# A change to a kernel

A Trainium2 kernel in Tile. Each change is traced through the code before it is run; then its result is given, and at the end why.

## The inputs

From the reference program:

~~~python
D_MODEL = 2048
BATCH = 1
SEQ = 256
DEPTH = 1
DEC_BATCH = 8
DEC_SEQ = 4
PAST_LEN = 2048
PAGE_SIZE = 128
D_RNN = D_MODEL // 2
RNN_BLOCKS = 16
RNN_BW = D_RNN // RNN_BLOCKS
CONV_W = 4
LRU_C = 8.0
D_GMLP = D_MODEL // 2
CHUNK = 128
GMLP_GROUPS = 8
GMLP_GW = D_GMLP // GMLP_GROUPS
D_FF = 5632
ALPHA = (2.0 * DEPTH) ** 0.25
BETA = (8.0 * DEPTH) ** -0.25
LN_EPS = 1e-5
N_MOD = 9
IN_COLS = 2 * D_RNN + 2 * D_GMLP + 2 * D_MODEL
kernel_name = "hybrid_rglru_chunkgmlp_macaron_decode_step"
_drawn_inputs = setup_inputs
def setup_inputs(seed: int = 0) -> dict:
    key = jax.random.key(seed)
    ks = jax.random.split(key, 32)
    f32 = jnp.float32
    L = DEPTH
    def nrm(k, shape, scale):
        return jax.random.normal(k, shape, f32) * scale
    a8 = jax.random.uniform(ks[20], (L, D_RNN), f32, 0.9, 0.999)
    a = a8 ** (1.0 / LRU_C)
    lam = jnp.log(a) - jnp.log1p(-a)
    return {
        'x_prompt': nrm(ks[0], (BATCH, SEQ, D_MODEL), 1.0),
        'x_sample': nrm(ks[1], (DEC_BATCH, DEC_SEQ, D_MODEL), 1.0),
        'state_conv': nrm(ks[2], (L, DEC_BATCH, CONV_W - 1, D_RNN), 1.0),
        'state_h': nrm(ks[3], (L, DEC_BATCH, D_RNN), 0.5),
        'c_prompt': nrm(ks[4], (BATCH, D_MODEL), 1.0),
        'c_sample': nrm(ks[5], (DEC_BATCH, D_MODEL), 1.0),
        'w_ada': nrm(ks[6], (L, D_MODEL, N_MOD * D_MODEL), 0.5 * D_MODEL ** -0.5),
        'b_ada': nrm(ks[7], (L, N_MOD * D_MODEL), 0.02),
        'ffn1_w_gu': nrm(ks[8], (L, D_MODEL, 2 * D_FF), D_MODEL ** -0.5),
        'ffn1_w_down': nrm(ks[9], (L, D_FF, D_MODEL), BETA * D_FF ** -0.5),
        'ffn2_w_gu': nrm(ks[10], (L, D_MODEL, 2 * D_FF), D_MODEL ** -0.5),
        'ffn2_w_down': nrm(ks[11], (L, D_FF, D_MODEL), BETA * D_FF ** -0.5),
        'w_in': nrm(ks[12], (L, D_MODEL, IN_COLS), D_MODEL ** -0.5),
        'conv_w': nrm(ks[13], (L, CONV_W, D_RNN), CONV_W ** -0.5),
        'conv_b': nrm(ks[14], (L, D_RNN), 0.02),
        'lru_wa': nrm(ks[15], (L, RNN_BLOCKS, RNN_BW, RNN_BW), RNN_BW ** -0.5),
        'lru_ba': nrm(ks[16], (L, D_RNN), 0.02),
        'lru_wx': nrm(ks[17], (L, RNN_BLOCKS, RNN_BW, RNN_BW), RNN_BW ** -0.5),
        'lru_bx': nrm(ks[18], (L, D_RNN), 0.02),
        'lru_lambda': lam,
        'gmlp_ln_g': 1.0 + nrm(ks[21], (L, D_GMLP), 0.02),
        'gmlp_ln_b': nrm(ks[22], (L, D_GMLP), 0.02),
        'gmlp_ws': nrm(ks[23], (L, GMLP_GROUPS, CHUNK, CHUNK), CHUNK ** -0.5),
        'gmlp_bs': 1.0 + nrm(ks[24], (L, GMLP_GROUPS, CHUNK), 0.1),
        'w_pa': nrm(ks[25], (L, D_RNN, D_MODEL), D_RNN ** -0.5),
        'w_pb': nrm(ks[26], (L, D_GMLP, D_MODEL), D_GMLP ** -0.5),
        'w_out': nrm(ks[27], (L, D_MODEL, D_MODEL), BETA * D_MODEL ** -0.5),
        'ln_g': 1.0 + nrm(ks[28], (L, 3, D_MODEL), 0.02),
        'ln_b': nrm(ks[29], (L, 3, D_MODEL), 0.02),
    }
def setup_inputs(seed=0):
    import zlib
    import numpy as np
    out = dict(_drawn_inputs(seed))
    spreads = {}
    factors = {'lru_ba': 8.0, 'lru_bx': 7.461, 'gmlp_ln_g': 2.747, 'gmlp_ln_b': 2.827, 'gmlp_bs': 6.547}
    for name, (base, spread) in spreads.items():
        noise = np.random.default_rng([zlib.crc32(name.encode()), seed]).standard_normal(out[name].shape)
        drawn = base * np.exp(spread * noise) if base else spread * noise
        out[name] = __import__('jax').numpy.asarray(drawn.astype(out[name].dtype))
    for name, factor in factors.items():
        out[name] = (out[name] * factor).astype(out[name].dtype)
    return out
~~~

## The kernel

This version passes the check below. Parts that the changes do not touch are left out, as marked.

~~~python
from contextlib import ExitStack
import numpy as np
import concourse.bass as bass
import concourse.tile as tile
from concourse import mybir
from concourse._compat import with_exitstack
from concourse.masks import make_identity
F32 = mybir.dt.float32
F32R = mybir.dt.float32r
AF = mybir.ActivationFunctionType
ALU = mybir.AluOpType
P = 128
D = 2048
KD = D // P
SEQ = 256
DB, DS = 8, 4
NS = DB * DS
T = SEQ + NS
DR = 1024
KR = DR // P
DFF = 5632
JF = DFF // P
JH = JF // 2
CW = 4
G = 8
CH = 128
NC = 1 + DB
NM = 9
CB = 8
ALPHA = 2.0 ** 0.25
EPS = 1e-5
LRU_C = 8.0
XP = SEQ + CW - 1
NXP = XP + DB * (DS + CW - 1)
TTS = ((0, 0, P, 0), (P, P, P, 0), (T - P, SEQ, NS, P - NS))
PLACES = ((0, 320), (16, 320), (8, 320))
UP, UO = 320, 16
TP = 320
KFIRST = 3
def gu_order(first):
    order = []
    if first:
        for f, n in Ada.FIRST:
            order += [(k, a) for j in range(JH) for a in (j, JF + j) for k in range(f, f + n)]
    for half in range(1 if first else 0, 2):
        js = list(range(half * JH, (half + 1) * JH))
        groups = [js[:KFIRST]] + [[j] for j in js[KFIRST:]] if half == 0 else [[j] for j in js]
        for g in groups:
            accs = [a for j in g for a in (j, JF + j)]
            if len(g) > 1:
                order += [(k, a) for k in range(KD) for a in accs]
            else:
                order += [(k, a) for a in accs for k in range(KD)]
    return order
def down_order():
    return [(k, o) for half in range(2) for o in range(KD) for k in range(half * JH, (half + 1) * JH)]
XR, GR, GU, GV, GA, GB = 0, KR, 2 * KR, 3 * KR, 4 * KR, 4 * KR + KD
IN_FIRST = [XR, XR + 1, GV, GV + 1, GV + 2, GV + 3]
def in_order():
    rest = [XR + i for i in range(2, KR)] + [GV + i for i in range(4, KR)] + [GR + i for i in range(KR)]
    rest += [GU + i for i in range(KR)]
    for m in range(KD):
        rest += [GA + m, GB + m]
    return [(k, o) for k in range(KD) for o in IN_FIRST] + [(k, o) for o in rest for k in range(KD)]
def ab_order():
    return [(k, o) for m in range(KD) for o in (m, KD + m) for k in range(KR)]
def out_order():
    return [(k, o) for half in range(2) for o in range(KD) for k in range(half * KR, (half + 1) * KR)]
def relay(w, order):
    k, n = w.shape
    v = w.reshape(k // P, P, n // P, P)
    idx = np.array(order)
    b = v[idx[:, 0], :, idx[:, 1], :]
    return np.ascontiguousarray(b.reshape(-1, CB, P, P).transpose(0, 2, 1, 3).reshape(-1, P, CB * P))
def cols(v):
    v = np.asarray(v)
    return np.ascontiguousarray(v.reshape(v.shape[:-1] + (-1, P)).transpose((v.ndim,) + tuple(range(v.ndim - 1)) + (v.ndim - 1,)))
class Ada:
    FIRST = ((0, 1), (1, 2), (3, 3), (6, 4), (10, 6))
    VECTORS = (2, 3, 4, 5, 6, 7, 8)
    def __init__(self, k):
        self.k = k
        self.pieces, self.vectors = 0, -1
        self.steps = self.run()
    @classmethod
    def groups(cls):
        out = []
        for f, n in cls.FIRST:
            if n < 3:
                out.append([[(0, f, n), (1, f, n)]])
            else:
                w = n if n < 5 else n // 2
                out.append([[(v, f + i, w)] for v in range(2) for i in range(0, n, w)])
        return out + [[[(v, 4 * j, 4)] for j in range(4)] for v in cls.VECTORS]
    @classmethod
    def units(cls, groups):
        ks = 4 // len(groups)
        return [[(i * ks + q, g) for g in range(len(groups)) for q in range(ks)] for i in range(KD // ks)]
    @classmethod
    def layout(cls, w):
        w = w.reshape(KD, P, NM * KD, P)
        out = {}
        for n, groups in enumerate(cls.groups()):
            cut = [np.concatenate([w[:, :, v * KD + t:v * KD + t + m] for v, t, m in g], axis=2) for g in groups]
            units = [np.stack([cut[g][k].reshape(P, -1) for k, g in u], axis=1) for u in cls.units(groups)]
            per = 512 // units[0].shape[2]
            out[f"w_ada{n}"] = np.stack([np.concatenate(units[i:i + per], axis=1) for i in range(0, len(units), per)])
        return out
    def product(self, n, groups):
        k, nc = self.k, self.k.nc
        dram = k.I[f"w_ada{n}"]
        units = self.units(groups)
        width = dram.shape[3]
        per = 512 // width
        ps = k.aux.tile([P, 512], F32, tag="aux", name=f"ada{n}")
        raws, done = {}, 0
        while done < len(units):
            m = min(k.batch if n else 1, len(units) - done)
            for i in range(done, done + m):
                if i % per == 0:
                    raws[i // per] = raw = k.stage(f"wa{n}_{i}", 4 * per, width)
                    for h in range(per):
                        nc.sync.dma_start(raw[:, 4 * h:4 * h + 4, :], dram[i // per][:, 4 * h:4 * h + 4, :])
            if n == 0:
                k.warm((14, 2, 3, 2)[done])
            for q, i in enumerate(reversed(range(done, done + m))):
                for j, (kk, _) in enumerate(units[i]):
                    mm = nc.tensor.matmul(ps[32 * j:32 * j + 32, :width], k.cT[:, kk, :],
                                          raws[i // per][:, 4 * (i % per) + j, :],
                                          start=(done + q == 0), stop=(done + q == len(units) - 1))
                    if k.pin:
                        k.tc.keep_in_program_order(mm)
            done += m
            if done < len(units):
                yield m
        sb = k.tmp.tile([P, 512], F32, tag="adas", name=f"adas{n}", bufs=1)
        nc.scalar.copy(sb[:, :width], ps[:, :width])
        tp = k.aux.tile([P, 4, 4, 32], F32, tag="aux", name=f"adat{n}")
        for c in range(width // P):
            nc.tensor.transpose(tp[:, c, :, :].rearrange("p j n -> p (j n)"), sb[:, c * P:(c + 1) * P], k.ident)
        if n == 0:
            k.warm(4)
        ks = 4 // len(groups)
        if ks == 4:
            (_, t, t1), (_, _, _) = groups[0]
            mod = k.mod01[:, :, t:t + t1, :]
            bias = k.b_ada[:, :2, t:t + t1].unsqueeze(3).to_broadcast([P, 2, t1, NC])
            parts = tp[:, :2 * t1, :, :NC].rearrange("p (v m) q n -> p v m n q", v=2)
            for v in range(2):
                nc.vector.tensor_reduce(mod[:, v], parts[:, v], mybir.AxisListType.X, ALU.add)
            nc.vector.tensor_tensor(mod, mod, bias, ALU.add)
            return m
        for g, parts in enumerate(groups):
            c = 0
            for v, t, t1 in parts:
                mod = k.mods[v][:, t:t + t1, :]
                for q in range(ks):
                    other = mod if q else k.b_ada[:, v, t:t + t1].unsqueeze(2).to_broadcast([P, t1, NC])
                    nc.vector.tensor_tensor(mod, tp[:, c:c + t1, g * ks + q, :NC], other, ALU.add)
                if v in (2, 8):
                    nc.vector.tensor_scalar(mod, mod, 0.5, None, ALU.mult)
                c += t1
        return m
    def run(self):
        for n, groups in enumerate(self.groups()):
            m = yield from self.product(n, groups)
            if n < len(self.FIRST):
                self.pieces += 1
            else:
                self.vectors = self.VECTORS[n - len(self.FIRST)]
            yield m
    def step(self):
        return next(self.steps, 1)
    def until_piece(self, n):
        while self.pieces < n:
            next(self.steps)
    def until(self, v):
        while self.vectors < v:
            next(self.steps)
class Stream:
    def __init__(self, k, name, dram):
        self.k, self.name, self.dram = k, name, dram
        self.i = self.loaded = 0
        self.parts = []
    def split(self, pin_high=False, pin_low=False):
        k, nc, c = self.k, self.k.nc, self.loaded
        self.loaded += 1
        n = f"{self.name}{c}"
        raw = k.wp.tile([P, CB * P], F32, tag="raw", name=f"r_{n}", bufs=4)
        nc.sync.dma_start(raw, self.dram[c])
        wh = k.wp.tile([P, CB * P], F32R, tag="wh", name=f"h_{n}", bufs=3)
        wl = k.wp.tile([P, CB * P], F32R, tag="wl", name=f"l_{n}", bufs=3)
        i = nc.scalar.copy(wh, raw)
        if pin_high:
            k.tc.keep_in_program_order(i)
        self.parts.append((wh, wl))
        def low():
            i = nc.vector.tensor_tensor(wl, raw, wh.bitcast(F32), ALU.subtract)
            if pin_low:
                k.tc.keep_in_program_order(i)
        return low
    def next(self):
        k = self.k
        b = self.i % CB
        if b == 0:
            k.tick()
            if not self.parts:
                with k.tc.high_priority(offset=k.ahead):
                    self.split(k.ahead < 30)()
            self.wh, self.wl = self.parts.pop(0)
        self.i += 1
        s = slice(b * P, (b + 1) * P)
        return self.wh[:, s], self.wl[:, s]
class Kernel:
    def __init__(self, ctx, tc, I, O):
        self.tc, self.nc = tc, tc.nc
        self.I, self.O = I, O
        pool = lambda **kw: ctx.enter_context(tc.tile_pool(**kw))
        self.const = pool(name="const", bufs=1)
        self.wp = pool(name="wp", bufs=2)
        self.act = pool(name="act", bufs=1)
        self.tmp = pool(name="tmp", bufs=2)
        self.mm = pool(name="mm", bufs=6, space=bass.MemoryType.PSUM)
        self.aux = pool(name="aux", bufs=2, space=bass.MemoryType.PSUM)
        self.n = 0
        self.debt, self.rate = 0.0, 0.0
        self.batch = 2
        self.later = []
        self.pin = False
        self.ada = None
        self.ahead = 0
    def tick(self):
        self.debt += self.rate
        while self.debt >= self.batch:
            self.debt -= self.ada.step()
        if self.later:
            f = self.later.pop(0)
            if f:
                f()
    def warm(self, n):
        ps = self.acc()
        for _ in range(n):
            self.tc.keep_in_program_order(self.nc.tensor.matmul(ps[:, :P], self.ones, self.ones, start=True, stop=True))
    def uid(self):
        self.n += 1
        return self.n
    def acc(self):
        return self.mm.tile([P, 512], F32, tag="mm", name=f"mm{self.uid()}")[:, :T]
    def tt(self, dtype=F32):
        return self.act.tile([P, TP], dtype, tag="t", name=f"t{self.uid()}", bufs=48)[:, :T]
    def place(self, stage):
        first, pitch = PLACES[stage]
        self.us2 = self.u[:, first:first + 2 * KD * pitch].rearrange("p (k h t) -> p k h t", h=2, t=pitch)
    def block(self, ps, st, x, first, last):
        nc = self.nc
        wh, wl = st.next()
        nc.tensor.matmul(ps, wh, x[0], start=first, stop=False)
        nc.tensor.matmul(ps, wh, x[1], start=False, stop=False)
        nc.tensor.matmul(ps, wl, x[0], start=False, stop=last)
    def gemm(self, ps, st, xs):
        for k, x in enumerate(xs):
            self.block(ps, st, x, k == 0, k == len(xs) - 1)
    def gemm_k_outer(self, accs, st, xs):
        for k, x in enumerate(xs):
            for ps in accs:
                self.block(ps, st, x, k == 0, k == len(xs) - 1)
    def split(self, x, new):
        nc = self.nc
        hi = new(F32R)
        lo = new(F32R)
        nc.scalar.copy(hi, x)
        nc.vector.tensor_tensor(lo, x, hi.bitcast(F32), ALU.subtract)
        return hi, lo
    @staticmethod
    def smp(ap):
        return ap.rearrange("p (b t) -> p b t", t=DS)
    @staticmethod
    def per(ap, n=DS):
        return ap.unsqueeze(2).to_broadcast([P, DB, n])
    def modulate(self, z, k, scale, shift):
        nc = self.nc
        u = self.tmp.tile([P, T], F32, tag="w", name=f"u32_{self.uid()}", bufs=4)
        us = self.smp(u[:, SEQ:])
        eng = nc.gpsimd if k else nc.vector
        eng.tensor_tensor(us, self.smp(z[:, SEQ:]), self.per(scale[:, k, 1:]), ALU.mult)
        eng.tensor_tensor(us, us, self.per(shift[:, k, 1:]), ALU.add)
        hi, lo = self.us2[:, k, 0, :T], self.us2[:, k, 1, :T]
        if k == 0:
            nc.scalar.activation(hi[:, :SEQ], z[:, :SEQ], AF.Identity, bias=shift[:, k, 0:1], scale=scale[:, k, 0:1])
            nc.scalar.copy(hi[:, SEQ:], u[:, SEQ:])
        nc.vector.tensor_scalar(u[:, :SEQ], z[:, :SEQ], scale[:, k, 0:1], shift[:, k, 0:1], ALU.mult, ALU.add)
        if k:
            nc.scalar.copy(hi, u)
        nc.vector.tensor_tensor(lo, u, hi.bitcast(F32), ALU.subtract)
        return hi, lo
    def normalise(self, which, scale, shift, mean, rstd, nxt):
        self.place(1 + which)
        nc, y, u = self.nc, self.y, self.us2
        wide = lambda a, n: a.unsqueeze(1).to_broadcast([P, n, a.shape[1]])
        def samples(k, n):
            z = y[:, k:k + n, SEQ:]
            if k:
                nc.vector.tensor_tensor(z, z, wide(mean[1][:, SEQ:], n), ALU.subtract)
                nc.vector.tensor_tensor(z, z, wide(rstd[1][:, SEQ:], n), ALU.mult)
            v = self.tmp.tile([P, KD, NS], F32, tag="adas", name=f"us{which}_{k}", bufs=1)[:, :n, :]
            v4, z4 = (a.rearrange("p k (b t) -> p k b t", t=DS) for a in (v, z))
            per = lambda a: a[:, k:k + n, 1:].unsqueeze(3).to_broadcast([P, n, DB, DS])
            nc.vector.tensor_tensor(v4, z4, per(scale), ALU.mult)
            nc.vector.tensor_tensor(v4, v4, per(shift), ALU.add)
            hi, lo = u[:, k:k + n, 0, SEQ:T], u[:, k:k + n, 1, SEQ:T]
            nc.scalar.copy(hi, v)
            nc.vector.tensor_tensor(lo, v, hi.bitcast(F32), ALU.subtract)
        def prompt(k):
            c = T if k == 0 else SEQ
            z = y[:, k, :c]
            nc.vector.tensor_tensor(z, z, mean[k > 0][:, :c], ALU.subtract)
            nc.vector.tensor_tensor(z, z, rstd[k > 0][:, :c], ALU.mult)
            z = y[:, k, :SEQ]
            v = self.tmp.tile([P, T], F32, tag="w", name=f"v{which}_{k}", bufs=4)[:, :SEQ]
            sc, sh = scale[:, k, 0:1], shift[:, k, 0:1]
            hi, lo = u[:, k, 0, :SEQ], u[:, k, 1, :SEQ]
            if k < 2:
                nc.scalar.activation(hi, z, AF.Identity, bias=sh, scale=sc)
                if k == 0:
                    samples(0, 1)
                nc.vector.tensor_scalar(v, z, sc, sh, ALU.mult, ALU.add)
            else:
                nc.scalar.activation(v, z, AF.Identity, bias=sh, scale=sc)
                nc.scalar.copy(hi, v)
            nc.vector.tensor_tensor(lo, v, hi.bitcast(F32), ALU.subtract)
        groups = {0: 1, 1: 3, 4: KD - 4}
        self.later = [None] * KD
        for k in range(KD):
            if k in groups and k:
                samples(k, groups[k])
            prompt(k)
            if k == 0:
                nxt.split(True, True)()
            self.later.append(lambda k=k: self.ln_residual(k, which))
        return [(u[:, k, 0, :T], u[:, k, 1, :T]) for k in range(KD)]
    def residual(self, o, ps, gate):
        nc = self.nc
        y = self.y
        t = self.tmp.tile([P, NS], F32, tag="rs", name=f"rs{self.uid()}", bufs=2)
        nc.vector.tensor_tensor(self.smp(t), self.smp(ps[:, SEQ:]), self.per(gate[:, o, 1:]), ALU.mult)
        nc.vector.scalar_tensor_tensor(y[:, o, :SEQ], ps[:, :SEQ], gate[:, o, 0:1], y[:, o, :SEQ], ALU.mult, ALU.add)
        nc.vector.tensor_tensor(y[:, o, SEQ:], y[:, o, SEQ:], t, ALU.add)
    def ln_begin(self):
        self.sum, self.sq, self.shift = self.tt(), self.tt(), None
    def ln_stats(self, o):
        nc, y = self.nc, self.y
        add = lambda out, a, b: nc.vector.tensor_tensor(out, a, b, ALU.add)
# ... lines 353 to 363 left out
        for t in (range(5) if o == 4 else (o,)):
# ... lines 365 to 370 left out
            q = self.tmp.tile([P, T], F32, tag="w", name=f"q{self.uid()}", bufs=4)
# ... lines 372 to 374 left out
    def ln_end(self):
        nc = self.nc
        keep = self.tc.keep_in_program_order
        self.pin = True
        self.batch = 2
        self.ada.step()
        self.batch = 1
        mom, mean = (self.acc(), self.acc()), self.acc()
        for ps, x in zip(mom, (self.sum, self.sq)):
            for i, (s, _, _, _) in enumerate(TTS):
                keep(nc.tensor.matmul(ps[:, i:i + 1], x[:, s:s + P], self.ones[:, 0:1], start=True, stop=True))
        keep(nc.tensor.matmul(mean, self.ones, self.sum, start=True, stop=True))
        self.ada.step()
        var = self.tmp.tile([P, 3], F32, tag="mv", name=f"mv{self.uid()}", bufs=2)
        sq = self.tmp.tile([P, 3], F32, tag="msq", name=f"msq{self.uid()}", bufs=2)
        nc.scalar.activation(sq, mom[0][:, :3], AF.Square)
        nc.vector.tensor_tensor(sq, mom[1][:, :3], sq, ALU.subtract)
        nc.vector.tensor_scalar(sq, sq, 0.0, EPS, ALU.max, ALU.add)
        nc.gpsimd.tensor_tensor(var, sq, self.mhalf[:, :3], ALU.pow)
        ps = self.acc()
        for i, (_, d, n, s) in enumerate(TTS):
            keep(nc.tensor.matmul(ps[:, d:d + n], var[:, i:i + 1].to_broadcast([P, P]), self.ident[:, s:s + n],
                                  start=True, stop=True))
        out = []
        for x in (mean, ps):
            sb = self.tmp.tile([P, T], F32, tag="w", name=f"ln{self.uid()}", bufs=4)
            nc.scalar.copy(sb, x)
            out.append((x, sb))
        self.ada.step()
        self.pin, self.batch = False, 4
        return out
    def inv_std(self, mv):
        nc = self.nc
        nc.vector.tensor_scalar(mv[:, :, 1], mv[:, :, 1], EPS, None, ALU.add)
        nc.gpsimd.tensor_tensor(mv[:, :, 1], mv[:, :, 1], self.mhalf[:, :mv.shape[1]], ALU.pow)
    def ln_mod(self, which, sh, sc):
        nc = self.nc
        scale = self.tmp.tile([P, KD, NC], F32, tag="lsc", name=f"lsc{which}", bufs=1)
        shift = self.tmp.tile([P, KD, NC], F32, tag="lsh", name=f"lsh{which}", bufs=1)
        wide = lambda a: a.unsqueeze(2).to_broadcast([P, KD, NC])
        nc.vector.tensor_tensor(scale, self.mods[sc], wide(self.ln_g[:, which, :]), ALU.mult)
        nc.vector.tensor_tensor(shift, self.mods[sc], wide(self.ln_b[:, which, :]), ALU.mult)
        nc.vector.tensor_tensor(shift, shift, self.mods[sh], ALU.add)
        return scale, shift
    def ln_residual(self, o, which):
        i = self.nc.scalar.activation(self.y[:, o, :], self.y[:, o, :], AF.Identity,
                                      bias=self.ln_ab[:, which, o:o + 1], scale=self.ln_ag[:, which, o:o + 1])
        self.tc.keep_in_program_order(i)
    def ffn(self, name, us, gate, after=None):
        nc = self.nc
        gu, dn = self.streams[f"{name}_gu"], self.streams[f"{name}_down"]
        def glu(g, v):
            s = self.tmp.tile([P, T], F32, tag="w", name=f"silu{self.uid()}", bufs=4)
            nc.scalar.activation(s, g, AF.Silu)
            nc.vector.tensor_tensor(s, s, v, ALU.mult)
            return self.split(s, self.tt)
        for half in range(2):
            hs = []
            n = JH
            if half == 1 and name == "f1":
                self.decay()
            if half == 0 and us is None:
                hs = self.first_half(gu, glu)
                us = self.us
                n = 0
            elif half == 0:
                self.batch = 4
                accs = [self.acc() for _ in range(2 * KFIRST)]
                self.gemm_k_outer(accs, gu, us)
                for j in range(KFIRST):
                    hs.append(glu(accs[2 * j], accs[2 * j + 1]))
                n -= KFIRST
            for _ in range(n):
                g = self.acc()
                self.gemm(g, gu, us)
                v = self.acc()
                self.gemm(v, gu, us)
                hs.append(glu(g, v))
            if half == 1:
                self.ln_begin()
            else:
                self.ada.until(8 if name == "f2" else 2)
            for o in range(KD):
                ps = self.acc()
                self.gemm(ps, dn, hs)
                if half == 1 and after and o == KD - 1:
                    with self.tc.high_priority(offset=self.ahead):
                        after.split()()
                        after.split()()
                self.residual(o, ps, gate)
                if half == 1:
                    self.ln_stats(o)
    def first_half(self, gu, glu):
        nc = self.nc
        self.us, hs = [], []
        part = {}
        pieces = Ada.FIRST
        for c, (f, n) in enumerate(pieces):
            self.ada.until_piece(c + 1)
            low = gu.split(True, True) if c == 0 else None
            for k in range(f, f + n):
                self.us.append(self.modulate(self.y[:, k, :], k, self.mods[1], self.mods[0]))
            if low:
                low()
            if c + 1 < len(pieces):
                steps = len(Ada.units(Ada.groups()[c + 1]))
                self.rate = steps / (0.8 * JH * 2 * n / CB)
            else:
                self.rate = 0.22
                self.batch = 4
            for j in range(JH):
                done = []
                for q in range(2):
                    ps = self.acc()
                    self.gemm(ps, gu, self.us[f:f + n])
                    if c == 0:
                        part[j, q] = self.tt()
                        if q == 0:
                            nc.scalar.copy(part[j, q], ps)
                        else:
                            nc.vector.tensor_copy(part[j, q], ps)
                    else:
                        nc.vector.tensor_tensor(part[j, q], part[j, q], ps, ALU.add)
                self.ahead = min(400, self.ahead + 5)
                if j == 1 and c + 1 < len(pieces):
                    f1, n1 = pieces[c + 1]
                    self.tc.keep_in_program_order(nc.sync.dma_start(self.y[:, f1:f1 + n1, :], self.I["x"][:, f1:f1 + n1, :]))
                if c + 1 == len(pieces):
                    hs.append(glu(part[j, 0], part[j, 1]))
        for k in range(KD):
            self.tc.keep_in_program_order(nc.scalar.mul(self.y[:, k, :], self.y[:, k, :], ALPHA))
        self.load_params()
        return hs
    def load_consts(self):
        nc, c, I = self.nc, self.const, self.I
        self.ident = c.tile([P, P], F32, name="ident")
        make_identity(nc, self.ident)
        self.ones = c.tile([P, P], F32, name="ones")
        nc.gpsimd.memset(self.ones, 1.0 / D)
        self.mhalf = c.tile([P, 4], F32, name="mhalf")
        nc.gpsimd.memset(self.mhalf, -0.5)
        self.cT = c.tile([P, KD, 32], F32, name="cT")
        nc.gpsimd.memset(self.cT, 0.0)
        cc = self.tt()[:, :KD * NC].rearrange("p (k n) -> p k n", n=NC)
        nc.sync.dma_start(cc, I["c"])
        nc.scalar.activation(self.cT[:, :, :NC], cc, AF.Silu)
        self.y = self.act.tile([P, KD, T], F32, name="y")
        self.u = self.act.tile([P, 2 * KD * UP + UO], F32R, name="u")
        self.place(0)
        n = Ada.FIRST[0][1]
        nc.scalar.dma_start(self.y[:, :n, :], I["x"][:, :n, :])
        self.b_ada = c.tile([P, NM, KD], F32, name="b_ada")
        nc.scalar.dma_start(self.b_ada, I["b_ada"])
        for v in (1, 4, 7):
            nc.vector.tensor_scalar(self.b_ada[:, v, :], self.b_ada[:, v, :], 1.0, None, ALU.add)
        self.mod01 = c.tile([P, 2, KD, NC], F32, name="mod01")
        self.mods = [self.mod01[:, 0], self.mod01[:, 1]] + [c.tile([P, KD, NC], F32, name=f"mod{v}") for v in range(2, NM)]
    def load_params(self):
        nc, c, I = self.nc, self.const, self.I
        keep = self.tc.keep_in_program_order
        self.ln_g = c.tile([P, 3, KD], F32, name="ln_g")
        keep(nc.gpsimd.dma_start(self.ln_g, I["ln_g"]))
        self.ln_b = c.tile([P, 3, KD], F32, name="ln_b")
        keep(nc.gpsimd.dma_start(self.ln_b, I["ln_b"]))
        self.ln_ag = c.tile([P, 2, KD], F32, name="ln_ag")
        self.ln_ab = c.tile([P, 2, KD], F32, name="ln_ab")
        nc.vector.tensor_scalar(self.ln_ag, self.ln_g[:, :2, :], ALPHA, None, ALU.mult)
        nc.vector.tensor_scalar(self.ln_ab, self.ln_b[:, :2, :], ALPHA, None, ALU.mult)
        self.rp = c.tile([P, 8, KR], F32, name="rp")
        keep(nc.gpsimd.dma_start(self.rp, I["rp"]))
        self.stc = c.tile([P, KR, DB, CW - 1], F32, name="stc")
        keep(nc.gpsimd.dma_start(self.stc, I["state_conv"]))
        self.sth = c.tile([P, KR, DB], F32, name="sth")
        keep(nc.gpsimd.dma_start(self.sth, I["state_h"]))
        self.ncv = c.tile([P, KR, NC, CW - 1], F32, name="ncv")
        self.nh = c.tile([P, KR, NC], F32, name="nh")
    def decay(self):
        nc, c = self.nc, self.const
        lam = self.rp[:, 7, :]
        t = [c.tile([P, KR], F32, name=f"sp{i}") for i in range(4)]
# ... lines 555 to 569 left out
        self.ls = c.tile([P, KR], F32, name="ls")
        self.nls = c.tile([P, KR], F32, name="nls")
        nc.vector.tensor_scalar(self.ls, p, -LRU_C, None, ALU.mult)
        nc.vector.tensor_scalar(self.nls, p, LRU_C, None, ALU.mult)
    def conv(self, i, ps):
        nc = self.nc
        xp = self.tmp.tile([P, NXP], F32, tag="xp", name=f"xp{i}", bufs=2)
        xs = xp[:, XP:].rearrange("p (b t) -> p b t", b=DB)
        nc.gpsimd.memset(xp[:, :CW - 1], 0.0)
        nc.gpsimd.tensor_copy(xs[:, :, :CW - 1], self.stc[:, i])
        nc.scalar.copy(xp[:, CW - 1:XP], ps[:, :SEQ])
        nc.scalar.copy(xs[:, :, CW - 1:], self.smp(ps[:, SEQ:]))
        nc.gpsimd.tensor_copy(self.ncv[:, i, 0, :], xp[:, SEQ:XP])
        nc.gpsimd.tensor_copy(self.ncv[:, i, 1:, :], xs[:, :, DS:])
        xc = self.tt()
        for dst, src in ((xc[:, :SEQ], lambda k: xp[:, k:k + SEQ]), (self.smp(xc[:, SEQ:]), lambda k: xs[:, :, k:k + DS])):
            w = lambda k: self.rp[:, k, i:i + 1]
            nc.vector.tensor_scalar(dst, src(0), w(0), self.rp[:, 4, i:i + 1], ALU.mult, ALU.add)
            for k in range(1, CW):
                nc.vector.scalar_tensor_tensor(dst, src(k), w(k), dst, ALU.mult, ALU.add)
        return xc
    def gates(self, i, xc):
        nc = self.nc
        out = []
        for w, b in ((self.wa, 5), (self.wx, 6)):
            ps = self.aux.tile([P, 512], F32, tag="aux", name=f"gate{self.uid()}")[:, :T]
            mm = nc.tensor.matmul(ps, w[:, i * P:(i + 1) * P], xc, start=True, stop=True)
            self.tc.keep_in_program_order(mm)
            s = self.tt()
            nc.scalar.activation(s, ps, AF.Sigmoid, bias=self.rp[:, b, i:i + 1])
            out.append(s)
        return out
    def lru(self, xcs, rs, igs):
        nc = self.nc
        ths, sqs = [], []
        for i in range(KR):
            th, sq = self.tt(), self.tmp.tile([P, T], F32, tag="w", name=f"sq{i}", bufs=4)
            nc.scalar.activation(th, rs[i], AF.Tanh, scale=self.nls[:, i:i + 1])
            nc.scalar.activation(rs[i], rs[i], AF.Exp, scale=self.ls[:, i:i + 1])
            nc.scalar.activation(sq, rs[i], AF.Square)
            nc.vector.scalar_tensor_tensor(th, sq, 1.0, th, ALU.add, ALU.mult)
            ths.append(th)
        for i in range(KR):
            nc.scalar.activation(ths[i], ths[i], AF.Sqrt)
            nc.gpsimd.memset(ths[i][:, 0:1], 1.0)
        for i in range(KR):
            a, b, m = rs[i], igs[i], ths[i]
            nc.gpsimd.tensor_tensor(b, b, xcs[i], ALU.mult)
            nc.vector.tensor_tensor(b, b, m, ALU.mult)
            a0 = self.smp(a[:, SEQ:])[:, :, 0]
            b0 = self.smp(b[:, SEQ:])[:, :, 0]
            t = self.tmp.tile([P, DB], F32, tag="h0", name=f"h0_{i}", bufs=2)
            nc.gpsimd.tensor_tensor(t, a0, self.sth[:, i], ALU.mult)
            nc.gpsimd.memset(a0, 0.0)
            nc.vector.tensor_tensor(b0, b0, t, ALU.add)
            nc.vector.tensor_tensor_scan(m, a, b, 0.0, ALU.mult, ALU.add)
            nc.gpsimd.tensor_copy(self.nh[:, i, 0:1], m[:, SEQ - 1:SEQ])
            nc.gpsimd.tensor_copy(self.nh[:, i, 1:], self.smp(m[:, SEQ:])[:, :, DS - 1])
        return ths
    def stage(self, name, n, width):
        return self.wp.tile([P, n, width], F32, tag="stage", name=name, bufs=4)
    def pair(self, name):
        t = self.stage(name, 2, 1024)
        return t[:, 0, :], t[:, 1, :]
    def gmlp(self, gvs, out):
        nc, I = self.nc, self.I
        gam, bet = self.pair("gambet")
        nc.sync.dma_start(gam, I["gmlp_g"].partition_broadcast(P))
        nc.sync.dma_start(bet, I["gmlp_b"].partition_broadcast(P))
        wst, bst = self.pair("wstbst")
        nc.sync.dma_start(wst, I["ws"])
        w3 = wst.rearrange("p (g t) -> p g t", g=G)
        nc.gpsimd.affine_select(w3, w3, [[0, G], [1, CH]], ALU.is_ge, 0.0, base=0, channel_multiplier=-1)
        nc.sync.dma_start(bst, I["bs"].partition_broadcast(P))
        b3 = bst.rearrange("p (g t) -> p g t", g=G)
        wss = self.const.tile([P, G, NS], F32, name="wss")
        self.tc.keep_in_program_order(nc.scalar.dma_start(wss, I["ws_s"]))
        nc.gpsimd.affine_select(wss, wss, [[0, G], [1, NS]], ALU.is_ge, 0.0, base=P - NS, channel_multiplier=-1)
        for i, (src, dst, n, first) in enumerate(TTS):
            v = self.act.tile([P, DR], F32, tag="vtok", name=f"vtok{i}", bufs=1)
            st = self.tmp.tile([P, 1, 2, 6], F32, tag="gst", name=f"gst{i}", bufs=2)
            for h in range(2):
                tp = self.aux.tile([P, 4, P], F32, tag="aux", name=f"gvt{i}_{h}")
                for q in range(4):
                    nc.tensor.transpose(tp[:, q, :], gvs[4 * h + q][:, src:src + P], self.ident)
                nc.scalar.copy(v[:, 512 * h:512 * h + 512], tp.rearrange("p a b -> p (a b)"))
                nc.vector.bn_stats(st[:, 0, h, :], v[:, 512 * h:512 * h + 512])
            mv = self.tmp.tile([P, 1, 2], F32, tag="gmv", name=f"gmv{i}", bufs=2)
# ... lines 658 to 662 left out
            if i == 2:
                nc.sync.dma_start(self.O["new_v"], v[first:first + n, :])
            yield
            for h in range(2):
                ps = self.aux.tile([P, 4, P], F32, tag="aux", name=f"gsp{i}_{h}")
                for q in range(4):
                    g = 4 * h + q
                    w = w3[:, g, :] if i < 2 else wss[:, g, :]
                    mm = nc.tensor.matmul(ps[:, q, :n], v[:, g * P:(g + 1) * P], w, start=True, stop=True)
                    if g == 0:
                        self.tc.keep_in_program_order(mm)
                for q in range(4):
                    g = 4 * h + q
                    if i < 2:
                        nc.vector.tensor_tensor(out[g][:, dst:dst + n], ps[:, q, :], b3[:, g, :], ALU.add)
                    else:
                        nc.vector.tensor_tensor(self.smp(out[g][:, dst:dst + n]), self.smp(ps[:, q, :n]),
                                                b3[:, g, :DS].unsqueeze(1).to_broadcast([P, DB, DS]), ALU.add)
    def mixing(self, us, gate, after):
        nc, I = self.nc, self.I
        win, wab, wo = (self.streams[n] for n in ("w_in", "w_ab", "w_out"))
        self.wa, self.wx = self.pair("wawx")
        nc.sync.dma_start(self.wa, I["lru_wa"])
        nc.sync.dma_start(self.wx, I["lru_wx"])
        xcs, rs, igs = [], [], []
        gvs, As, Bs = [], [], []
        hs = sm = steps = None
        waiting = []
        self.batch = 2
        T0 = 11
        def xr(i, ps):
            xcs.append(self.conv(i, ps))
        def rgate(i):
            r, g = self.gates(i, xcs[i])
            rs.append(r), igs.append(g)
        def gv(i, ps):
            gvs.append(self.tt())
            nc.scalar.copy(gvs[i], ps)
        def gr(i, ps):
            s = self.tmp.tile([P, T], F32, tag="w", name=f"gelu{i}", bufs=4)
            nc.scalar.activation(s, ps, AF.Gelu_apprx_tanh)
            nc.vector.tensor_tensor(s, s, hs[i], ALU.mult)
            As.append(self.split(s, self.tt))
        def gu(i, ps):
            nc.vector.tensor_tensor(sm[i], sm[i], ps, ALU.mult)
            Bs.append(self.split(sm[i], self.tt))
        accs = [self.acc() for _ in IN_FIRST]
        self.gemm_k_outer(accs, win, us)
        for i in range(4):
            gv(i, accs[2 + i])
        for i in range(2):
            xr(i, accs[i])
        for n, (f, i) in enumerate([(xr, i) for i in range(2, KR)] + [(gv, i) for i in range(4, KR)]
                                   + [(f, i) for f in (gr, gu) for i in range(KR)]):
            ps = self.acc()
            self.gemm(ps, win, us)
            waiting.append((f, i, ps))
            if n == T0:
                sm = [self.tt() for _ in range(G)]
                steps = self.gmlp(gvs, sm)
            if n >= T0 and (n - T0) % 3 == 0:
                next(steps, None)
            if f != gu or n >= T0 + 9:
                for g, j, p in waiting:
                    g(j, p)
                waiting = []
            if n < KR:
                rgate(n)
            if n == KR - 1:
                hs = self.lru(xcs, rs, igs)
                nc.sync.dma_start(self.O["new_conv"], self.ncv)
                nc.sync.dma_start(self.O["new_h"], self.nh)
        self.batch = 4
        for half in range(2):
            ms = []
            for _ in range(KR):
                sg = []
                for q in range(2):
                    ps = self.acc()
                    self.gemm(ps, win, us)
                    s = self.tmp.tile([P, T], F32, tag="w", name=f"sg{self.uid()}", bufs=4)
                    nc.scalar.activation(s, ps, AF.Sigmoid)
                    sg.append(s)
                for q, xs in enumerate((As, Bs)):
                    ps = self.acc()
                    self.gemm(ps, wab, xs)
                    nc.vector.tensor_tensor(sg[q], sg[q], ps, ALU.mult)
                nc.vector.tensor_tensor(sg[0], sg[0], sg[1], ALU.add)
                ms.append(self.split(sg[0], self.tt))
            if half == 1:
                self.ln_begin()
            for o in range(KD):
                ps = self.acc()
                self.gemm(ps, wo, ms)
                if half == 1 and o == KD - 1:
                    with self.tc.high_priority(offset=self.ahead):
                        after.split()()
                        after.split()()
                self.residual(o, ps, gate)
                if half == 1:
                    self.ln_stats(o)
    def run(self):
        nc = self.nc
        self.load_consts()
        self.ada = Ada(self)
        self.streams = {n: Stream(self, n, self.I[n]) for n in ("f1_gu", "f1_down", "w_in", "w_ab", "w_out", "f2_gu", "f2_down")}
        m = self.mods
        self.ffn("f1", None, m[2], self.streams["w_in"])
        self.ada.until(4)
        for which in range(2):
            scale, shift = self.ln_mod(which, *((3, 4), (6, 7))[which])
            mean, rstd = self.ln_end()
            us = self.normalise(which, scale, shift, mean, rstd, self.streams[("w_in", "f2_gu")[which]])
            if which == 0:
                self.mixing(us, m[5], self.streams["f2_gu"])
                self.ada.until(7)
            else:
                self.ffn("f2", us, m[8])
        mean, rstd = self.ln_end()
        y = self.y
        sizes = (1, 1, 2, 2, 2, 2, 2, 1)
        pieces = [(sum(sizes[:i]), n) for i, n in enumerate(sizes)]
        wide = lambda x, n: x.unsqueeze(1).to_broadcast([P, n, T])
        affine = lambda i: dict(scale=self.ln_g[:, 2, i:i + 1], bias=self.ln_b[:, 2, i:i + 1])
        def centre(k, n):
            nc.vector.tensor_tensor(y[:, k:k + n, :], y[:, k:k + n, :], wide(mean[0], n), ALU.subtract)
        for p in pieces[:3]:
            centre(*p)
        last = sum(sizes)
        for i, (k, n) in enumerate(pieces):
            z = y[:, k:k + n, :]
            nc.vector.tensor_tensor(z, z, wide(rstd[0], n), ALU.mult)
            for t in range(k, k + n):
                nc.scalar.activation(y[:, t, :], y[:, t, :], AF.Identity, **affine(t))
            nc.sync.dma_start(self.O["y"][:, k:k + n, :], z)
            if i + 3 < len(pieces):
                centre(*pieces[i + 3])
            if i % 2 == 1 and last < KD:
                z = y[:, last, :]
                nc.gpsimd.tensor_tensor(z, z, mean[1], ALU.subtract)
                nc.gpsimd.tensor_tensor(z, z, rstd[1], ALU.mult)
                nc.gpsimd.tensor_scalar(z, z, self.ln_g[:, 2, last:last + 1], self.ln_b[:, 2, last:last + 1], ALU.mult, ALU.add)
                nc.sync.dma_start(self.O["y"][:, last, :], z)
                last += 1
@with_exitstack
def trunk_kernel(ctx: ExitStack, tc: tile.TileContext, I, O):
    Kernel(ctx, tc, I, O).run()
OUTS = {
# ... lines 811 to 815 left out
def layout(x):
    x = {k: np.asarray(v) for k, v in x.items()}
    f = np.float32
    A = {}
# ... lines 820 to 866 left out
def kernel(**inputs):
    import concourse.bacc as bacc
    from concourse.bass_utils import run_bass_kernel_spmd
    arrays = layout(inputs)
    nc = bacc.Bacc("TRN2", target_bir_lowering=False, num_devices=1, dynamic_dma_scratch_size=4096)
    I = {n: nc.dram_tensor(f"in_{n}_dram", a.shape, F32, kind="ExternalInput").ap() for n, a in arrays.items()}
    O = {n: nc.dram_tensor(f"out_{n}_dram", s, F32, kind="ExternalOutput").ap() for n, s in OUTS.items()}
    with tile.TileContext(nc) as tc:
        trunk_kernel(tc, I, O)
    r = run_bass_kernel_spmd(nc, [{f"in_{n}_dram": a for n, a in arrays.items()}], core_ids=[0])
    return unlay({n: r.results[0][f"out_{n}_dram"] for n in OUTS})
~~~

## The check

Each version is built for the chip and then run in the instruction-level simulator with its race detector on. The run must end, and the outputs must be finite and agree with the reference within bounds. A version can fail by a data race, a semaphore race, a deadlock, NaN or inf, wrong values, a read of memory that it has not written, or a refusal by the build. The simulator fills memory that was never written with NaN and refuses most reads of bytes that still belong to an earlier tile. Tile gives a tile its slot at its first write; tiles of one tag take their slots in the order in which the code first writes them, while other ready work may be reordered; a deadlock over slots is found when the kernel is built.

## Change 1, to the kernel above

~~~diff
--- before.py
+++ after.py
@@ -7,6 +7,7 @@
 from concourse.masks import make_identity
 F32 = mybir.dt.float32
 F32R = mybir.dt.float32r
+BF16 = mybir.dt.bfloat16
 AF = mybir.ActivationFunctionType
 ALU = mybir.AluOpType
 P = 128
@@ -33,8 +34,8 @@
 XP = SEQ + CW - 1
 NXP = XP + DB * (DS + CW - 1)
 TTS = ((0, 0, P, 0), (P, P, P, 0), (T - P, SEQ, NS, P - NS))
-PLACES = ((0, 320), (16, 320), (8, 320))
-UP, UO = 320, 16
+PLACES = ((0, 320), (0, 320), (0, 320))
+UP, UO = 320, 0
 TP = 320
 KFIRST = 3
 def gu_order(first):
@@ -81,6 +82,7 @@
     def __init__(self, k):
         self.k = k
         self.pieces, self.vectors = 0, -1
+        self.mid = False
         self.steps = self.run()
     @classmethod
     def groups(cls):
@@ -106,6 +108,19 @@
             per = 512 // units[0].shape[2]
             out[f"w_ada{n}"] = np.stack([np.concatenate(units[i:i + per], axis=1) for i in range(0, len(units), per)])
         return out
+    def split(self, name, dram, parts):
+        k, nc = self.k, self.k.nc
+        w1, w2, w3 = parts
+        with k.tc.high_priority(offset=k.ahead):
+            raw = k.wp.tile([P, CB * P], F32, tag="raw", name=name, bufs=4).rearrange("p (a b) -> p a b", a=2)
+            nc.sync.dma_start(raw, dram)
+            nc.scalar.copy(w1, raw)
+            nc.vector.tensor_tensor(raw, raw, w1, ALU.subtract)
+            nc.scalar.copy(w2, raw)
+            nc.vector.tensor_tensor(w3, raw, w2, ALU.subtract)
+    def finish(self):
+        while self.mid:
+            next(self.steps)
     def product(self, n, groups):
         k, nc = self.k, self.k.nc
         dram = k.I[f"w_ada{n}"]
@@ -116,6 +131,25 @@
         raws, done = {}, 0
         while done < len(units):
             m = min(k.batch if n else 1, len(units) - done)
+            halves = n >= len(self.FIRST) and not k.pin
+            if halves:
+                parts = [k.stage(f"w{p}_{n}_{done}", 8, width, BF16) for p in range(3)]
+                for q in range(m):
+                    for h in (0, 2):
+                        self.split(f"wa{n}_{done + q}_{h}", dram[done + q][:, h:h + 2, :],
+                                   [w[:, 4 * q + h:4 * q + h + 2, :] for w in parts])
+                        self.mid = (q, h) != (m - 1, 2)
+                        if self.mid:
+                            yield 0.5
+                for q in range(m):
+                    for p, w in enumerate(parts):
+                        for j, (kk, _) in enumerate(units[done + q]):
+                            nc.tensor.matmul(ps[32 * j:32 * j + 32, :width], k.cs[:, kk, :], w[:, 4 * q + j, :],
+                                             start=(done + q + p == 0), stop=(p == 2 and done + q == len(units) - 1))
+                done += m
+                if done < len(units):
+                    yield 0.5
+                continue
             for i in range(done, done + m):
                 if i % per == 0:
                     raws[i // per] = raw = k.stage(f"wa{n}_{i}", 4 * per, width)
@@ -157,10 +191,13 @@
                 for q in range(ks):
                     other = mod if q else k.b_ada[:, v, t:t + t1].unsqueeze(2).to_broadcast([P, t1, NC])
                     nc.vector.tensor_tensor(mod, tp[:, c:c + t1, g * ks + q, :NC], other, ALU.add)
+                    if n >= len(self.FIRST):
+                        for r in (NC, 2 * NC):
+                            nc.vector.tensor_tensor(mod, tp[:, c:c + t1, g * ks + q, r:r + NC], mod, ALU.add)
                 if v in (2, 8):
                     nc.vector.tensor_scalar(mod, mod, 0.5, None, ALU.mult)
                 c += t1
-        return m
+        return 0.5 if halves else m
     def run(self):
         for n, groups in enumerate(self.groups()):
             m = yield from self.product(n, groups)
@@ -231,7 +268,7 @@
         self.ahead = 0
     def tick(self):
         self.debt += self.rate
-        while self.debt >= self.batch:
+        while self.debt >= (0.5 if self.ada.pieces == len(Ada.FIRST) else self.batch):
             self.debt -= self.ada.step()
         if self.later:
             f = self.later.pop(0)
@@ -401,7 +438,7 @@
             nc.scalar.copy(sb, x)
             out.append((x, sb))
         self.ada.step()
-        self.pin, self.batch = False, 4
+        self.pin, self.batch = False, 2
         return out
     def inv_std(self, mv):
         nc = self.nc
@@ -438,7 +475,7 @@
                 us = self.us
                 n = 0
             elif half == 0:
-                self.batch = 4
+                self.batch = 2
                 accs = [self.acc() for _ in range(2 * KFIRST)]
                 self.gemm_k_outer(accs, gu, us)
                 for j in range(KFIRST):
@@ -455,6 +492,9 @@
             else:
                 self.ada.until(8 if name == "f2" else 2)
             for o in range(KD):
+                if half == 1 and o == KD - 4:
+                    self.ada.finish()
+                    self.rate = 0.0
                 ps = self.acc()
                 self.gemm(ps, dn, hs)
                 if half == 1 and after and o == KD - 1:
@@ -476,12 +516,14 @@
                 self.us.append(self.modulate(self.y[:, k, :], k, self.mods[1], self.mods[0]))
             if low:
                 low()
+            if c == 1:
+                self.split_c()
             if c + 1 < len(pieces):
                 steps = len(Ada.units(Ada.groups()[c + 1]))
                 self.rate = steps / (0.8 * JH * 2 * n / CB)
             else:
-                self.rate = 0.22
-                self.batch = 4
+                self.rate = 0.26
+                self.batch = 2
             for j in range(JH):
                 done = []
                 for q in range(2):
@@ -505,6 +547,15 @@
             self.tc.keep_in_program_order(nc.scalar.mul(self.y[:, k, :], self.y[:, k, :], ALPHA))
         self.load_params()
         return hs
+    def split_c(self):
+        nc, cs = self.nc, self.cs
+        rest = self.tt()[:, :KD * NC].rearrange("p (k n) -> p k n", n=NC)
+        c = self.cT[:, :, :NC]
+        nc.gpsimd.memset(cs, 0.0)
+        nc.scalar.copy(cs[:, :, :NC], c)
+        nc.vector.tensor_tensor(rest, c, cs[:, :, :NC], ALU.subtract)
+        nc.scalar.copy(cs[:, :, NC:2 * NC], rest)
+        nc.vector.tensor_tensor(cs[:, :, 2 * NC:3 * NC], rest, cs[:, :, NC:2 * NC], ALU.subtract)
     def load_consts(self):
         nc, c, I = self.nc, self.const, self.I
         self.ident = c.tile([P, P], F32, name="ident")
@@ -518,6 +569,7 @@
         cc = self.tt()[:, :KD * NC].rearrange("p (k n) -> p k n", n=NC)
         nc.sync.dma_start(cc, I["c"])
         nc.scalar.activation(self.cT[:, :, :NC], cc, AF.Silu)
+        self.cs = c.tile([P, KD, 32], BF16, name="cs")
         self.y = self.act.tile([P, KD, T], F32, name="y")
         self.u = self.act.tile([P, 2 * KD * UP + UO], F32R, name="u")
         self.place(0)
@@ -626,8 +678,8 @@
             nc.gpsimd.tensor_copy(self.nh[:, i, 0:1], m[:, SEQ - 1:SEQ])
             nc.gpsimd.tensor_copy(self.nh[:, i, 1:], self.smp(m[:, SEQ:])[:, :, DS - 1])
         return ths
-    def stage(self, name, n, width):
-        return self.wp.tile([P, n, width], F32, tag="stage", name=name, bufs=4)
+    def stage(self, name, n, width, dtype=F32):
+        return self.wp.tile([P, n, width], dtype, tag="stage", name=name, bufs=4)
     def pair(self, name):
         t = self.stage(name, 2, 1024)
         return t[:, 0, :], t[:, 1, :]
@@ -688,7 +740,7 @@
         gvs, As, Bs = [], [], []
         hs = sm = steps = None
         waiting = []
-        self.batch = 2
+        self.rate = 0.0
         T0 = 11
         def xr(i, ps):
             xcs.append(self.conv(i, ps))
@@ -732,7 +784,7 @@
                 hs = self.lru(xcs, rs, igs)
                 nc.sync.dma_start(self.O["new_conv"], self.ncv)
                 nc.sync.dma_start(self.O["new_h"], self.nh)
-        self.batch = 4
+        self.rate = 0.36
         for half in range(2):
             ms = []
             for _ in range(KR):
@@ -751,7 +803,12 @@
                 ms.append(self.split(sg[0], self.tt))
             if half == 1:
                 self.ln_begin()
+            else:
+                self.ada.until(5)
             for o in range(KD):
+                if half == 1 and o == KD - 6:
+                    self.ada.finish()
+                    self.rate = 0.0
                 ps = self.acc()
                 self.gemm(ps, wo, ms)
                 if half == 1 and o == KD - 1:
@@ -775,6 +832,7 @@
             us = self.normalise(which, scale, shift, mean, rstd, self.streams[("w_in", "f2_gu")[which]])
             if which == 0:
                 self.mixing(us, m[5], self.streams["f2_gu"])
+                self.rate = 0.22
                 self.ada.until(7)
             else:
                 self.ffn("f2", us, m[8])
~~~

### Trace

1. Hunks in order.
- `BF16` is defined.
- `PLACES` offsets become 0, `UO` 0: `u` is `[P, 10240]` F32R.
- `Ada.mid`, `Ada.split` (tag "raw", bufs 4; ScalarE copies, VectorE subtracts) and `finish` are added.
- `product`: a `halves` branch with three BF16 "stage" tiles and matmuls with `k.cs` into the "aux" tile `ps`; two extra adds from `tp` columns `NC:3*NC`; return value.
- `tick` threshold becomes 0.5 after the FIRST pieces.
- `batch` 4 becomes 2 in `ln_end`, `ffn`, `first_half`; `finish()` and `rate = 0.0` at `o == KD - 4`.
- `split_c` fills the new const `cs` `[P, 16, 32]` BF16; `stage` takes a dtype.
- `mixing`: rates 0.0 and 0.36, `until(5)`, `finish()` at `KD - 6`; `run`: rate 0.22.

2. `u`. `place` slices `0:2*16*320 = 10240`, exactly the tile. The three layouts already overlapped almost wholly; Tile tracks them as one tile.

3. Space and shapes. For a VECTORS product there are 4 groups, `ks = 1`, 16 units, `width = 512`, `per = 1`, `dram` is `[16, P, 4, 512]`. A part is `8*512*2 = 8192` bytes, equal to `pair` (`2*1024*4`) and to the fp32 raw (`4*512*4`), so the tag does not grow. `cs` adds `16*32*2 = 1024` bytes, `u` loses 64. The total cannot be formed. `raw` `[P, 2, 512]` matches `dram[..][:, h:h+2, :]`. With `m <= 2`, `4*q+h+2 <= 8`. For `m = 1` columns 4:8 are neither written nor read.

4. Operands. The matmul has BF16 `cs[:, kk, :]` (32 columns) and BF16 `w`, output fp32 on PSUM partitions `32j:32j+32`: column tiles of one bank. The Trainium skill, "PSUM — Partial Sum Buffer", says different column tiles may use a bank together and that `first_mm` clears bits per written quadrant. `start` holds only at `done+q+p == 0`, for each `j`. Each add has one PSUM input. The subtracts are SBUF to SBUF from partition 0.

5. Values. `cs` is zeroed, then columns 0:9, 9:18, 18:27 take three BF16 terms, at `c == 1`, before product 5 first reads it. Three terms times three terms give near-fp32 accuracy. In the fp32 path under `pin`, `cT` columns 9:32 are zero, so those partitions add 0. Can a product begin in the fp32 path? Then `start=(done+q == 0)` writes all 32 partitions with zeros there; the extra adds stay right.

6. Can the fp32 path resume in the middle of a batch? After a mid yield the generator stays in the `halves` branch whatever `pin` is, so no unit is skipped. At entry to the fp32 path `per = 1` makes every `i` allocate its raw.

7. Step accounting. One batch is 4 steps of 0.5, a product 32 steps. `until(2)` ends on the yield in `run`; `mid` was set False at `(m-1, 2)`. In f1 half 1: gu has `22*2*16/8 = 88` ticks, down up to `o = 12` has `12*22/8 = 33`; 121 ticks at 0.26 give about 63 steps plus any debt left over. Products for vectors 3 and 4 need 64. After `finish()`, vector 4 is done or `until(4)` finishes it; both end with vector 4 complete, unless leftover debt exceeds one step, which would start vector 5.

8. First `ln_end`. `pin` is True: step 1 starts vector 5 in fp32 with `m = 2` (two stage tiles, matmuls follow at once), steps 2 and 3 take one unit each; `done = 4`. No stage tile stays live. Debt after `finish()` is below 0.5, rate 0, so ticks do not step Ada in `mixing`'s first part.

9. Stage slots in `mixing`. `wawx` is read last by `rgate(7)` at `n = 7`. `gambet` and `wstbst` are written at `n = 11`; generator steps come at `n = 11, 14, 17, 20`, and the fourth runs the last spatial matmuls and adds. The lines that read `gam`, `bet` are left out (658 to 662), before the yield. All three tiles are released by work traced before `rate = 0.36`, so the three parts find slots. Any batch needs 3 of 4 slots, and the next batch's `w1` takes the fourth; its `w2` waits on matmuls traced earlier. No cycle arises there.

10. The long life of `ps`. A product's `ps` holds one of 2 "aux" slots; `gates` and `gmlp` use the other, each tile evacuated before the next is written. At a product's end `tp` takes the second slot after `sb` (tag "adas", bufs 1) is copied. `us` tiles of "adas" are confined to `normalise`, where no tick steps Ada.

11. "raw" slots. `Stream.split()` followed by `low()` releases raw after `wh` and `wl` (bufs 3) get slots. At `o = 15`, `after.split()()` twice plus the current stream's pair fill the 3 slots, as before; an Ada raw traced then could wait, but rate is 0 from `o = 12` (`o = 10` in `mixing`). The remaining blocks there: `block` ticks once per `o`, with debt under 0.5. Ada raws are released by `w3`, which needs only a stage slot freed by earlier matmuls.

12. `mixing` second part. Per `m`: win `32/8 = 4` ticks, wab 2; half 0 gives 48 ticks, about 34 steps: 24 finish vector 5, 10 go into vector 6. `until(5)` is met before `residual` reads `m[5]`. Then 16 + 48 + 10 = 74 ticks give about 53 steps: vector 6 needs 22, leaving 31 of 32 for vector 7; `finish()` completes the open batch. With 48 + 16 + 48 + 10: total ticks 122, `122*0.36 = 43.9`, 87 or 88 steps; 24+32+32 = 88. Either way vector 7 ends at `finish()` or on the tick.

13. Is rate 0.22 live across the second `normalise`? `nxt.split` does not tick; ticks resume in f2, where vector 8 has `done = 4`. `until(8)` precedes the read of `m[8]`. After exhaustion `step()` returns 1 and `mid` is False, so `finish()` cannot raise.

14. Priority. `high_priority(offset=k.ahead)` lets an Ada split run early. Could an early ScalarE copy into a stage slot block the queue? Tile grants the slot at the first write, in traced order within the tag, and the release depends on earlier-traced work. The in-place `raw = raw - w1` follows the copy by a tracked dependency; the Trainium skill, "VectorE: DVE Perf Modes", warns of partial overlap, and this one is exact. A `keep_in_program_order` matmul in `ln_end` follows only earlier work.

15. Weighing. No certain fault appears. Possible ones: SBUF overflow by about 960 net bytes (build refusal), then a slot cycle from priorities. The riskiest new access is the read of `tp[..., r:r + NC]`, closed by `nc.gpsimd.memset(self.cT, 0.0)`, `memset(cs, 0.0)` and the 32-partition matmul outputs. The forecast is a pass.

Verdict before the run: it passes the check (chance of passing: 66 in 100).

### Result

The version passed the check. It also gave the right result on a Trainium2 chip.

## Why change 1 passed

A near version read memory that it had not written, or went out of bounds:

~~~text
RuntimeError: Attempt to read data for sbuf tensor cs_87 (id: 11) accessed memory that's uninitialized
~~~

From that version to this one:

~~~diff
--- before.py
+++ after.py
@@ -517,9 +517,10 @@
             if low:
                 low()
+            if c == 1:
+                self.split_c()
             if c + 1 < len(pieces):
                 steps = len(Ada.units(Ada.groups()[c + 1]))
                 self.rate = steps / (0.8 * JH * 2 * n / CB)
             else:
-                self.split_c()
                 self.rate = 0.26
                 self.batch = 2
~~~

The fragile place is the new constant `cs`: `split_c` alone writes it, and every `halves` matmul reads `k.cs[:, kk, :]`. Since `halves = n >= len(self.FIRST) and not k.pin`, the first read comes when Ada enters the product for vector 2.

That can happen before the last FIRST piece starts. In trip `c = 3` the rate is 16 / (0.8·22·2·4/8) ≈ 0.91 over 22 ticks: 20 units for a product of 16. Once that product ends, `pieces == 5`, the `tick` threshold drops to 0.5, and the surplus of about 9 (4 of the 16 units were already done in `c = 2`, and about 1 unit of debt was carried in) buys some 18 steps of 0.5. Four steps make one batch with its matmuls on `cs`.

The near version called `split_c()` in the `else` branch, at `c = 4`, after those matmuls were traced: hence "cs_87 ... uninitialized". Here `if c == 1: self.split_c()` comes first. In trips `c <= 2`, debt stays under 2 after each tick and their 6, 11 and 16 ticks add about 5.5 + 10 + 9.7 ≈ 25 units, short of the 4 + 8 + 8 + 16 = 36 units of products 1 to 4. The memset covers all 32 columns.

The rule comes from the message (the read of the unwritten `cs` was refused) and the code: Tile orders a read only after writes traced before it. The near version on a chip: not run.

The trace in hindsight. Step 5 decided it: `cs` is filled "at `c == 1`, before product 5 first reads it", true but never counted through `tick`; the read falls in `c = 3`.

False steps:
- 7: it left out the surplus of `c = 3`, the 33 ticks of `c = 4` and the 44 ticks of the half 0 down loop. Vector 2 ends on a tick in `c = 4`, so `until(2)` does nothing. About 9.15 + (33 + 44 + 121)·0.26 ≈ 60.6 units give 121 steps: 96 for vectors 2 to 4 and 25 into vector 5, which `finish()` takes to `done = 14`.
- 8: "step 1 starts vector 5 in fp32" and `done = 4` are false. The first step ends vector 5 with its last two units, and the next two start vector 6, leaving `done = 2`.
- 11: "`block` ticks once per `o`" holds in `mixing` only; in `ffn` an `o` has 22 blocks, so two or three ticks.
- 12: the tick counts (48, 74, 122) hold, but their assignment to vectors is false. The 88 steps give 28 to vector 6, 32 to vector 7 and 28 to vector 8.
- 13: "vector 8 has `done = 4`" is false. It stands at `done = 14` after `mixing`, and the first step of the second `ln_end` completes it.
- 15: "riskiest new access is the read of `tp[..., r:r + NC]`"; the near run shows it was the read of `cs`.

Step 9 rested on left-out `gmlp` lines. The result settles the SBUF space and slot-cycle doubts. The case that step 7 set aside, an early start of vector 5, is the one that occurs, and it does no harm.

To carry over. When a generator is stepped by a rate-and-debt counter and a new branch reads a new tile, count the ticks to find the earliest trip that reaches the branch, surplus debt included, and check that the tile's writer is traced before it.
